# A change to a kernel

A Trainium2 kernel in Tile for eight cores. Each change is traced through the code before it is run; then its result is given, and at the end why.

## The inputs

From the reference program:

~~~python
D_MODEL = 1024
BATCH = 1
SEQ = 1024
DEPTH = 1
D_MIX = D_MODEL
HEAD_DIM = 128
GM_HEADS = 4
GM_WIDTH = GM_HEADS * HEAD_DIM
GM_CHUNK = 128
DN_HEADS = 4
DN_DK = 128
DN_DV = 128
DN_KEY = DN_HEADS * DN_DK
DN_VAL = DN_HEADS * DN_DV
DN_CHUNK = 64
CONV_W = 4
D_IN = 2 * GM_WIDTH + 2 * DN_KEY + 2 * DN_VAL + 2 * DN_HEADS
N_EXPERTS = 32
TOP_K = 4
D_FF = D_MODEL
SWIGLU_LIMIT = 7.0
SWIGLU_ALPHA = 1.702
MOE_BLOCK = 128
EPS = 1e-6
kernel_name = "hymba_gmlp_gdn_moe_layer"
_drawn_inputs = setup_float32
def setup_float32(seed: int = 0) -> dict:
    key = jax.random.key(0)
    ks = jax.random.split(key, 20)
    f32 = jnp.float32
    nrm = lambda k, shape, scale: jax.random.normal(k, shape, f32) * scale
    gain = lambda k, shape: 1.0 + 0.02 * jax.random.normal(k, shape, f32)
    dt = jnp.exp(jax.random.uniform(ks[8], (DEPTH, DN_HEADS), f32, np.log(1e-3), np.log(1e-1)))
    return {
        "x": nrm(ks[0], (BATCH, SEQ, D_MODEL), 1.0),
        "norm_mix_g": gain(ks[1], (DEPTH, D_MODEL)),
        "w_in": nrm(ks[2], (DEPTH, D_MODEL, D_IN), D_MODEL ** -0.5),
        "gm_norm_g": gain(ks[3], (DEPTH, GM_HEADS, HEAD_DIM)),
        "gm_ws": nrm(ks[4], (DEPTH, GM_HEADS, GM_CHUNK, GM_CHUNK), GM_CHUNK ** -0.5),
        "gm_bs": gain(ks[5], (DEPTH, GM_HEADS, GM_CHUNK)),
        "dn_conv_w": nrm(ks[6], (DEPTH, CONV_W, 3 * DN_KEY), CONV_W ** -0.5),
        "dn_a_log": jnp.log(jax.random.uniform(ks[7], (DEPTH, DN_HEADS), f32, 1.0, 16.0)),
        "dn_dt_bias": dt + jnp.log(-jnp.expm1(-dt)),
        "dn_norm_g": gain(ks[9], (DEPTH, DN_DV)),
        "w_out": nrm(ks[10], (DEPTH, D_MIX, D_MODEL), D_MIX ** -0.5),
        "norm_ffn_g": gain(ks[11], (DEPTH, D_MODEL)),
        "router_w": nrm(ks[12], (DEPTH, D_MODEL, N_EXPERTS), D_MODEL ** -0.5),
        "router_b": nrm(ks[13], (DEPTH, N_EXPERTS), 0.01),
        "exp_w_gu": nrm(ks[14], (DEPTH, N_EXPERTS, D_MODEL, 2 * D_FF), D_MODEL ** -0.5),
        "exp_b_gu": nrm(ks[15], (DEPTH, N_EXPERTS, 2 * D_FF), 0.01),
        "exp_w_down": nrm(ks[16], (DEPTH, N_EXPERTS, D_FF, D_MODEL), D_FF ** -0.5),
        "exp_b_down": nrm(ks[17], (DEPTH, N_EXPERTS, D_MODEL), 0.01),
        "final_norm_g": gain(ks[18], (D_MODEL,)),
    }
def setup_float32(seed=0):
    import zlib
    import numpy as np
    out = dict(_drawn_inputs(seed))
    spreads = {}
    factors = {'gm_norm_g': 2.924, 'exp_b_gu': 8.0, 'exp_b_down': 8.0, 'final_norm_g': 2.9}
    for name, (base, spread) in spreads.items():
        noise = np.random.default_rng([zlib.crc32(name.encode()), seed]).standard_normal(out[name].shape)
        drawn = base * np.exp(spread * noise) if base else spread * noise
        out[name] = __import__('jax').numpy.asarray(drawn.astype(out[name].dtype))
    for name, factor in factors.items():
        out[name] = (out[name] * factor).astype(out[name].dtype)
    return out
def setup_inputs():
    return {k: jnp.asarray(v).astype(jnp.bfloat16) for k, v in setup_float32(0).items()}
~~~

## The kernel

This version passes the check below. Parts that the changes do not touch are left out, as marked.

~~~python
import concourse.bass as bass
from concourse import mybir
from concourse.libnrt import PhysicalAddress, get_dma_mask_from_physical, logical_to_physical_core_id
F32 = mybir.dt.float32
BF = mybir.dt.bfloat16
U32 = mybir.dt.uint32
I32 = mybir.dt.int32
AF = mybir.ActivationFunctionType
OP = mybir.AluOpType
PSUM = bass.MemoryType.PSUM
GROUPS = [list(range(8))]
EPS = 1e-6
W = 256
NJ = W // 128
NEARLY = 5
NLATER = 3
TRASH = 1024
WARM = 16
def input_shard_spec():
    ax = ("core_a", "core_b", "hbm")
    return {
        "exp_w_gu": (None, ax, None, None),
        "exp_b_gu": (None, ax, None),
        "exp_w_down": (None, ax, None, None),
    }
def kernel(tc, ins, outs):
    nc = tc.nc
    out = outs[0]
    V, A, G, T, S = nc.vector, nc.scalar, nc.gpsimd, nc.tensor, nc.sync
    pid = nc.partition_id()
    head = pid // 2
    half = pid % 2
    chunk = half * 4 + head
    hn_all = nc.dram_tensor("hn_all", [1024, 1024], BF)
    h1d = nc.dram_tensor("h1d", [128, 1024], F32)
    partial = [nc.dram_tensor(f"partial{n}", [1024 + 256, 512], BF) for n in range(2)]
    const_cm = tc.tile_pool(name="const", bufs=1)
    const = const_cm.__enter__()
    wpool_cm = tc.tile_pool(name="wexp", bufs=5)
    wpool = wpool_cm.__enter__()
    ps_cm = tc.tile_pool(name="ps", bufs=1, space=PSUM)
    psp = ps_cm.__enter__()
    turn = [0]
    def bank(i, shape, dt=F32):
        return psp.tile(shape, dt, name=f"bank{i}", tag=f"bank{i}")
    def ps(shape, dt=F32):
        turn[0] = (turn[0] + 1) % 8
        return bank(turn[0], shape, dt)
    def cst(shape, dt, name):
        return const.tile(shape, dt, name=name, tag=name)
    tables = {"switch": None, "used": []}
    def nosync(first, then):
        tc.add_manual_dep(then.ins, first.ins.name,
                          mybir.DependencyInfo(mybir.DependencyClass.NoSync, mybir.DependencyReason.DATA),
                          reason="activation table")
    def sync(first, then):
        tc.add_manual_dep(then.ins, first.ins.name,
                          mybir.DependencyInfo(mybir.DependencyClass.Sync, mybir.DependencyReason.DATA), reason="order")
    def table(name):
        sw = A.preload_act_table_set(name)
        for u in tables["used"]:
            nosync(u, sw)
        if tables["switch"] is not None:
            nosync(tables["switch"], sw)
        tables["switch"], tables["used"] = sw, []
    def act_fn(*args, **kw):
        r_ = A.activation(*args, **kw)
        nosync(tables["switch"], r_)
        tables["used"].append(r_)
        return r_
    epsc = cst([128, 1], F32, "epsc")
    V.memset(epsc[:], EPS)
    def rsqrt(out_, in_, scale):
        act_fn(out_, in_, AF.Ln, bias=epsc[0:out_.shape[0], :], scale=scale)
        return act_fn(out_, out_, AF.Exp, scale=-0.5)
    mhalf = cst([128, 4], F32, "mhalf")
    G.memset(mhalf[:], -0.5)
    def power(out_, in_):
        return G.tensor_tensor(out_, in_, mhalf[:, 0:in_.shape[1]], OP.pow)
    x = ins["x"]
    w3 = ins["w_in"][0].rearrange("(k p) c -> p k c", p=128)
    S1 = tc.tile_pool(name="s1", bufs=1)
    cur = [S1.__enter__()]
    def sb(shape, dt, name, tag=None, pool=None):
        return (pool or cur[0]).tile(shape, dt, name=name, tag=tag or name)
    mixers = cur[0]
    SE = tc.tile_pool(name="se", bufs=1, side="right")
    early = SE.__enter__()
    def se(shape, dt, name, tag=None):
        return early.tile(shape, dt, name=name, tag=tag or name)
# ... lines 91 to 116 left out
    rows2 = se([12, 128], BF, "rows2")
    S.dma_start(rows2[0:4, :], ins["gm_bs"][0])
    S.dma_start(rows2[4:12, :], ins["norm_ffn_g"][0].rearrange("(k p) -> k p", p=128))
    ones_bf = cst([128, 128], BF, "ones_bf")
# ... lines 121 to 126 left out
    id_bf = cst([128, 128], BF, "id_bf")
    G.affine_select(out=id_bf[:], in_=ones_bf[:], pattern=[[-1, 128]], compare_op=OP.is_equal,
                    fill=0.0, base=0, channel_multiplier=1)
    flag = sb([128, 1], F32, "flag")
# ... lines 131 to 133 left out
    tri = sb([128, 128], BF, "tri")
# ... lines 135 to 137 left out
    G.affine_select(out=tri[:], in_=ones_bf[:], pattern=[[1, 128]], compare_op=OP.is_ge, fill=0.0,
                    base=0, channel_multiplier=-1)
    G.affine_select(out=gtx[:], in_=ones_bf[:], pattern=[[-1, 128]], compare_op=OP.is_ge, fill=0.0,
                    base=-1, channel_multiplier=1)
    pwarm = bank(7, [128, 4, 128])
    vecs = sb([128, 32], F32, "vecs")
# ... lines 144 to 149 left out
    gmix, cw, bs, gffn = vecs[:, 0:8], vecs[:, 8:20], vecs[:, 20:24], vecs[:, 24:32]
    dg = se([128, 3, 4, 128], BF, "dg")
    def diagonals(i):
        for j in range(4):
            G.tensor_scalar(dg[:, i, j, :], id_bf[:], cw[:, 4 * i + j:4 * i + j + 1], 0.5 if i == 1 else None, OP.mult,
                            *([OP.mult] if i == 1 else []))
    for i in (1, 2, 0):
        diagonals(i)
    DD = [sb([128, 2, 2, 128], BF, f"DD{g2}") for g2 in range(2)]
# ... lines 159 to 172 left out
    for c in range(4):
        if c % 2:
            V.scalar_tensor_tensor(sq[:, 1, :], xt[:, c, :], 1.0, xt[:, c, :], OP.mult, OP.mult, accum_out=ss[:, c:c + 1])
        else:
            A.activation(sq[:, 0, :], xt[:, c, :], AF.Square, accum_out=ss[:, c:c + 1])
        rsqrt(rr[:, c:c + 1], ss[:, c:c + 1], 1.0 / 1024)
        V.tensor_scalar(xt[:, c, :], xt[:, c, :], rr[:, c:c + 1], None, OP.mult)
        for k in range(8):
            T.transpose(pt[k // 2][:, k % 2, c, :], xt[:, c, k * 128:(k + 1) * 128], id_bf[:])
        if c % 2:
            for k in range(8):
                to, fr = xT[:, k, c * 128 - 125:c * 128 + 131], pt[k // 2][:, k % 2, c - 1:c + 1, :].rearrange("p c t -> p (c t)")
                if k % 2:
                    A.activation(to, fr, AF.Copy, scale=gmix[:, k:k + 1])
                else:
                    V.tensor_scalar(to, fr, gmix[:, k:k + 1], None, OP.mult)
        if c == 0:
            pth = bank(6, [128, 8, 4], BF)
            for k in range(8):
                T.transpose(pth[:, k, :], xh[:, k * 128:(k + 1) * 128], id_bf[0:4, 0:4])
            hx = sb([128, 8, 4], F32, "hx")
            V.tensor_copy(hx[:], pth[:])
            hq = sb([128, 8, 4], F32, "hq")
            V.tensor_tensor(hq[:], hx[:], hx[:], OP.mult)
            hqs = sb([128, 4], F32, "hqs")
            V.tensor_reduce(out=hqs[:], in_=hq[:].rearrange("p k t -> p t k"), op=OP.add, axis=mybir.AxisListType.X)
            V.memset(ones_f[:], 1.0)
            pth2 = bank(6, [128, 4])
            T.matmul(pth2[:], lhsT=ones_f[:], rhs=hqs[:], start=True, stop=True)
            rrh = sb([128, 4], F32, "rrh")
            rsqrt(rrh[:], pth2[:], 1.0 / 1024)
            V.tensor_scalar(rrh[:], rrh[:], flag[:, 0:1], None, OP.mult)
            V.tensor_tensor(hx[:], hx[:], gmix[:].unsqueeze(2).to_broadcast([128, 8, 4]), OP.mult)
            V.tensor_tensor(xT[:, :, 0:3], hx[:, :, 0:3], rrh[:, 0:3].unsqueeze(1).to_broadcast([128, 8, 3]), OP.mult)
    for k in range(0, 8, 4):
        S.dma_start(wgm[:, k:k + 4, :], w3[:, k:k + 4, 0:1024])
    ws = se([128, 4, 128], BF, "ws")
    S.dma_start(ws[:], ins["gm_ws"][0].rearrange("h t s -> t h s"))
    gmg = se([128, 512], BF, "gmg")
    S.dma_start(gmg[:], ins["gm_norm_g"].rearrange("o h c -> o (h c)").to_broadcast([128, 512]))
    wout = sb([128, 8, 1024], BF, "wout")
    wo3 = ins["w_out"][0].rearrange("(k p) c -> p k c", p=128)
    for k in range(0, 8, 4):
        S.dma_start(wout[:, k:k + 4, :], wo3[:, k:k + 4, :])
    xo = cst([128, 1024], BF, "xo")
    S.dma_start(xo[:], x[0, bass.ds(chunk * 128, 128), :])
    rw = cst([128, 8, 32], BF, "rw")
    S.dma_start(rw[:], ins["router_w"][0].rearrange("(k p) e -> p k e", p=128))
    rb = cst([128, 32], BF, "rb")
    S.dma_start(rb[:], ins["router_b"][0:1, :].to_broadcast([128, 32]))
    fg = cst([128, 1024], BF, "fg")
    S.dma_start(fg[:], ins["norm_ffn_g"][0:1, :].to_broadcast([128, 1024]))
    bds = cst([32, 1024], BF, "bds")
    S.dma_start(bds[:], ins["exp_b_down"][0])
    bgu_r = cst([64, 128], BF, "bgu_r")
    S.dma_start(bgu_r[:], ins["exp_b_gu"][0].rearrange("e (m p) -> (e m) p", p=128))
    fing = cst([128, 256], BF, "fing")
    for c in range(4):
        S.dma_start(fing[c::4, :], ins["final_norm_g"][c * 256:(c + 1) * 256].rearrange("(o d) -> o d", o=1).to_broadcast([32, 256]))
    wexp = [[None] * 3 for _ in range(4)]
    def expert_part(n):
        e, i = n // 3, n % 3
        if i < 2:
            return ins["exp_w_gu"][0, e].rearrange("(k p) c -> p k c", p=128)[:, :, i * 1024:(i + 1) * 1024]
        return ins["exp_w_down"][0, e].rearrange("(k p) c -> p k c", p=128)
    def load_rows(n, k0, k1, after=None, behind=None):
        e, i = n // 3, n % 3
        if k0 == 0:
            pool = wpool2 if NEARLY <= n < NEARLY + NLATER else wpool
            wexp[e][i] = pool.tile([128, 8, 1024], BF, name="wexp", tag="wexp")
        if after is not None:
            held.append(G.tensor_copy(wexp[e][i][:, k0, 0:1], after))
            if behind is not None:
                nosync(behind, held[-1])
        load = S.dma_start(wexp[e][i][:, k0:k1, :], expert_part(n)[:, k0:k1, :])
        if streaming[0]:
            if len(queued) > 1:
                sync(queued[-2], load)
            if queued:
                nosync(queued[-1], load)
            queued.append(load)
    streaming = [False]
    held = []
    queued = []
    def load_expert_part(n, after=None, behind=None):
        for k in (0, 4):
            load_rows(n, k, k + 4, after, behind)
    for n in range(2):
        load_expert_part(n)
    aexp = sb([128, 4], F32, "aexp")
    act_fn(aexp[:], alog[:], AF.Exp)
    hv = sb([128, 2], F32, "hv")
    V.tensor_scalar(hv[:, 0:1], aexp[:, bass.ds(head, 1)], -1.0, None, OP.mult)
    V.tensor_copy(hv[:, 1:2], dtb[:, bass.ds(head, 1)])
    pab = bank(4, [128, 4, 8])
    for c in range(4):
# ... lines 269 to 275 left out
    tg = sb([128, 2, 4, 128], BF, "tg")
    pa_, pb_ = (pab[:, :, bass.ds(head + 4 * i, 1)].rearrange("p c a -> p (c a)") for i in range(2))
    V.tensor_scalar(sp[:], pa_, hv[:, 1:2], None, OP.add)
    V.tensor_scalar(sp2[:, 4:8], pb_, -1.0, 80.0, OP.mult, OP.min)
# ... lines 280 to 287 left out
    V.tensor_copy(ghb[:, 0, :], gg[:])
    trib = tri[:].unsqueeze(1).to_broadcast([128, 4, 128])
    V.tensor_tensor(tg[:, 0], trib, ghb[:, 0, :].unsqueeze(2).to_broadcast([128, 4, 128]), OP.mult)
    V.tensor_tensor(ghb[:, 1, :], gg[:], ghb[:, 0, :], OP.subtract)
    V.tensor_tensor(tg[:, 1], trib, ghb[:, 1, :].unsqueeze(2).to_broadcast([128, 4, 128]), OP.mult)
    pd = bank(0, [128, 4, 128])
    for i in range(2):
        T.matmul(pd[:], lhsT=gtx[:], rhs=tg[:, i], start=(i == 0), stop=(i == 1))
    pgc = bank(2, [128, 8])
    for i in range(2):
        T.matmul(pgc[:, 0:4], lhsT=tri[:], rhs=ghb[:, i, :], start=(i == 0), stop=(i == 1))
    for i in range(2):
        T.matmul(pgc[:, 4:8], lhsT=ones_bf[:], rhs=ghb[:, i, :], start=(i == 0), stop=(i == 1))
    dec = sb([128, 4, 128], F32, "dec")
    act_fn(dec[:], pd[:], AF.Exp)
# ... lines 303 to 308 left out
    for i in range(2):
        T.matmul(pgr[:], lhsT=ones_bf[:], rhs=tg[:, i], start=(i == 0), stop=(i == 1))
    egr = sb([128, 4, 128], F32, "egr")
    act_fn(egr[:], pgr[:], AF.Exp)
# ... lines 313 to 318 left out
    def project(i, b0, b1):
        pp = [bank(b0, [128, 260]), bank(b1, [128, 256])]
        for h, (lo, hi) in enumerate(halves):
            for k in range(8):
                T.matmul(pp[h][:, 0:hi - lo], lhsT=wqkv[:, k, i, :], rhs=xT[:, k, lo:hi], start=(k == 0), stop=(k == 7))
            if h:
                V.tensor_copy(pre[:, i, lo:hi], pp[h][:, 0:hi - lo])
            else:
                A.activation(pre[:, i, lo:hi], pp[h][:, 0:hi - lo], AF.Copy)
    def convolve(i, pc, h):
        hs = slice(h * 256, (h + 1) * 256)
        for j in range(4):
            T.matmul(pc[:, hs], lhsT=dg[:, i, j, :], rhs=pre[:, i, h * 256 + j:h * 256 + j + 256], start=(j == 0), stop=(j == 3))
        return hs
    def squares(i, pn, h):
        hs = slice(h * 256, (h + 1) * 256)
        V.tensor_tensor(sqk[:, hs], act[:, i, hs], act[:, i, hs], OP.mult)
        for c in (2 * h, 2 * h + 1):
            T.matmul(pn[:, c:c + 1], lhsT=sqk[:, c * 128:(c + 1) * 128], rhs=ones_bf[:, 0:1], start=True, stop=True)
    project(1, 5, 6)
    pck = bank(7, [128, 512])
# ... lines 340 to 343 left out
    LT = sb([128, 4, 128], BF, "LT")
    for h in range(2):
        hs = convolve(1, pck, h)
        act_fn(thk[:, hs], pck[:, hs], AF.Tanh)
        V.scalar_tensor_tensor(kT[:, hs], thk[:, hs], 1.0, pck[:, hs], OP.add, OP.mult)
        squares(1, pn, h)
        c2 = slice(2 * h, 2 * h + 2)
        for c in (2 * h, 2 * h + 1):
            T.matmul(pG[:, c, :], lhsT=kT[:, c * 128:(c + 1) * 128], rhs=kT[:, c * 128:(c + 1) * 128], start=True, stop=True)
        V.tensor_scalar(rden[:, c2], pn[:, c2], EPS, None, OP.add)
        V.reciprocal(dd[:, c2], rden[:, c2])
# ... lines 355 to 357 left out
    def even(ap, s_, w=0):
        return ap.rearrange("p c (b w f) -> p c b w f", w=2, f=s_)[:, :, :, w, :]
    for li in range(7):
        s_ = 1 << li
        for g2 in range(2):
# ... lines 363 to 368 left out
            for c in range(2):
                T.matmul(p_t4[:, c], lhsT=LT[:, 2 * g2 + c, :], rhs=De[:, c], start=True, stop=True)
            for c in range(2):
                V.tensor_tensor(Te[:, c], p_t4[:, c], lvl[:, li, :].rearrange("p (b f) -> p b f", f=s_), OP.mult)
# ... lines 373 to 375 left out
            elif li < 6:
                for c in range(2):
                    T.matmul(pD4[0][:, c], lhsT=id_bf[:], rhs=De[:, c], start=True, stop=False)
                    T.matmul(pD4[0][:, c], lhsT=Dt[:, c, :], rhs=Te[:, c], start=False, stop=True)
                A.activation(De, pD4[0], AF.Copy)
            for c in range(2):
                T.matmul(pD4[1][:, c], lhsT=id_bf[:], rhs=Do[:, c], start=True, stop=False)
                T.matmul(pD4[1][:, c], lhsT=Tn[:, c, :], rhs=Do[:, c], start=False, stop=True)
            A.activation(Do, pD4[1], AF.Copy)
    rk = sb([128, 4], F32, "rk")
    nk = sb([128, 4], F32, "nk")
# ... lines 387 to 391 left out
    decm = sb([128, 4, 128], F32, "decm")
    G.tensor_tensor(decm[:], dec[:], tri[:].unsqueeze(1).to_broadcast([128, 4, 128]), OP.mult)
    rhs = sb([128, 4, 256], BF, "rhs")
    ak = sb([128, 4, 256], BF, "ak")
    pk = bank(5, [128, 4, 128], BF)
    for c in range(4):
        T.transpose(pk[:, c, :], kT[:, c * 128:(c + 1) * 128], id_bf[:])
    for c in range(4):
        V.tensor_scalar(rhs[:, c, 0:128], pk[:, c, :], eg[:, c:c + 1], None, OP.mult)
# ... lines 401 to 404 left out
    for h in range(2):
        hs = convolve(2, pcv, h)
        act_fn(vT[:, hs], pcv[:, hs], AF.Silu)
    pv2 = bank(4, [128, 4, 128], BF)
    for c in range(4):
        T.transpose(pv2[:, c, :], vT[:, c * 128:(c + 1) * 128], id_bf[:])
    for c in range(4):
        V.tensor_scalar(rhs[:, c, 128:256], pv2[:, c, :], nk[:, c:c + 1], None, OP.mult)
    project(0, 6, 4)
    pcq = bank(7, [128, 512])
    for h in range(2):
        hs = convolve(0, pcq, h)
        act_fn(qT[:, hs], pcq[:, hs], AF.Silu)
    pA = bank(6, [128, 4, 128])
    for c in range(4):
        T.matmul(pA[:, c, :], lhsT=kT[:, c * 128:(c + 1) * 128], rhs=qT[:, c * 128:(c + 1) * 128], start=True, stop=True)
        V.scalar_tensor_tensor(ak[:, c, 0:128], pA[:, c, :], rk[:, c:c + 1], decm[:, c, :], OP.mult, OP.mult)
    qd = egr
    G.tensor_tensor(qd[:], qT.rearrange("p (c t) -> p c t", t=128), egr[:], OP.mult)
    pz = bank(5, [128, 4, 128])
    for c in range(4):
        for k in range(8):
            T.matmul(pz[:, c, :], lhsT=xT[:, k, 3 + c * 128:131 + c * 128], rhs=wz[:, k, :], start=(k == 0), stop=(k == 7))
    zg = sb([128, 4, 128], F32, "zg")
    act_fn(zg[:], pz[:], AF.Silu)
    dngf = sb([128, 128], F32, "dngf")
    G.tensor_scalar(dngf[:], dng[:], 1.0, None, OP.mult)
    G.tensor_tensor(zg[:], zg[:], dngf[:].unsqueeze(1).to_broadcast([128, 4, 128]), OP.mult)
    pnq = bank(4, [128, 4])
    for h in range(2):
        squares(0, pnq, h)
    sig = sb([128, 4], F32, "sig")
    V.tensor_scalar(sig[:], pnq[:], EPS, 128.0, OP.add, OP.mult)
    power(sig[:], sig[:])
    mixT = sb([128, 8, 128], BF, "mixT")
    rwf = sb([128, 8, 32], F32, "rwf")
    gst = {}
    def gmlp():
        gb = se([128, 8, 512], BF, "gb", "xt")
        xTo = gb[:, 6:8, :].rearrange("p a (k t) -> p (a k) t", t=128)
        G.tensor_copy(xTo, xT[:, :, bass.ds(head * 128 + 3, 128)])
        gu_, gv_, gsq, vn = (gb[:, i, :] for i in range(4))
        wsT = gb[:, 4, :].rearrange("p (h t) -> p h t", t=128)
        table("gelu_and_others")
        pv = bank(7, [128, 512])
        for k in range(8):
            T.matmul(pv[:], lhsT=xTo[:, k, :], rhs=wgm[:, k, 512:1024], start=(k == 0), stop=(k == 7))
        act_fn(gv_, pv[:], AF.Gelu)
        pu = bank(5, [128, 512])
        for k in range(8):
            T.matmul(pu[:], lhsT=xTo[:, k, :], rhs=wgm[:, k, 0:512], start=(k == 0), stop=(k == 7))
        act_fn(gu_, pu[:], AF.Gelu)
        gss = sb([128, 4], F32, "gss")
        G.tensor_tensor(gsq, gv_, gv_, OP.mult)
        V.tensor_reduce(out=gss[:], in_=gsq.rearrange("p (h c) -> p h c", c=128), op=OP.add, axis=mybir.AxisListType.X)
        table("natural_log_exp_and_others")
        rsqrt(gss[:], gss[:], 1.0 / 128)
        gst.update(gb=gb, gss=gss)
    bgu = cst([128, 64], F32, "bgu")
    def gmlp_tail(behind):
        gb, gss = gst["gb"], gst["gss"]
        gu_, gv_, gsq, vn = (gb[:, i, :] for i in range(4))
        wsT = gb[:, 4, :].rearrange("p (h t) -> p h t", t=128)
        for h in range(4):
            hs = slice(h * 128, (h + 1) * 128)
            nosync(behind, V.scalar_tensor_tensor(vn[:, hs], gv_[:, hs], gss[:, h:h + 1], gmg[:, hs], OP.mult, OP.mult))
        vecs2_ps = bank(0, [128, 12], BF)
        T.transpose(vecs2_ps[:], rows2[:], id_bf[0:12, 0:12])
        nosync(behind, V.tensor_copy(vecs[:, 20:32], vecs2_ps[:]))
        pw = bank(4, [128, 4, 128], BF)
        for h in range(4):
            T.transpose(pw[:, h, :], ws[:, h, :], id_bf[:])
        nosync(behind, V.tensor_tensor(wsT, pw[:], tri[:].unsqueeze(1).to_broadcast([128, 4, 128]), OP.mult))
        G.tensor_tensor(rwf[:], rw[:], gffn[:].unsqueeze(2).to_broadcast([128, 8, 32]), OP.mult)
        pg = bank(0, [128, 4, 128])
        for h in range(4):
            T.matmul(pg[:, h, :], lhsT=wsT[:, h, :], rhs=vn[:, h * 128:(h + 1) * 128], start=True, stop=True)
        mixa = gb[:, 5, :].rearrange("p (h c) -> p h c", c=128)
        for h in range(4):
            V.scalar_tensor_tensor(mixa[:, h, :], pg[:, h, :], bs[:, h:h + 1], gu_[:, h * 128:(h + 1) * 128], OP.add, OP.mult)
        pm = bank(3, [128, 4, 128], BF)
        for h in range(4):
            T.transpose(pm[:, h, :], mixa[:, h, :], id_bf[:])
        A.activation(mixT[:, 0:4, :], pm[:], AF.Copy)
        bgu_ps = bank(7, [128, 64], BF)
        T.transpose(bgu_ps[:], bgu_r[:], id_bf[0:64, 0:64])
        nosync(behind, V.tensor_copy(bgu[:], bgu_ps[:]))
        bup = bgu[:].rearrange("p (e i m) -> p e i m", e=4, i=2)[:, :, 1, :]
        V.tensor_scalar(bup, bup, 1.0, None, OP.add)
    G.tensor_copy(id_f[:], id_bf[:])
    wu = sb([128, 4, 256], BF, "wu")
    Q = sb([128, 4, 128], BF, "Q")
    MT = sb([128, 4, 128], BF, "MT")
    st = sb([128, 5, 128], BF, "st")
    ph = sb([128, 4, 128], BF, "ph")
    V.memset(st[:, 0, :], 0.0)
    for c in range(4):
        pwu = bank(c, [128, 256])
        T.matmul(pwu[:], lhsT=DD[c // 2][:, 1, c % 2, :], rhs=rhs[:, c, :], start=True, stop=True)
        A.activation(wu[:, c, :], pwu[:], AF.Copy, scale=sc[:, c:c + 1])
    for c in range(4):
        pq = bank(c, [128, 256])
        T.matmul(pq[:], lhsT=wu[:, c, 0:128], rhs=ak[:, c, :], start=True, stop=True)
        V.scalar_tensor_tensor(MT[:, c, :], id_f[:], eg[:, 4 + c:5 + c], pq[:, 128:256], OP.mult, OP.subtract)
        V.tensor_tensor(Q[:, c, :], qd[:, c, :], pq[:, 0:128], OP.subtract)
        pst = bank(4, [128, 128])
        T.matmul(pst[:], lhsT=ak[:, c, 128:256], rhs=wu[:, c, 128:256], start=True, stop=(c == 0))
        if c:
            T.matmul(pst[:], lhsT=MT[:, c, :], rhs=st[:, c, :], start=False, stop=True)
        A.activation(st[:, c + 1, :], pst[:], AF.Copy)
    st_all = sb([128, 8, 128], BF, "st_all", "tg")
    with tc.collective(replica_groups=GROUPS, shared_outs=[st_all[:]], sems=1) as cc:
        (recv,) = cc.sems
        inc = cc.remote_dma_broadcast_einops(st_all[:], st[:, 4, :], remote_sem=recv, repeat="R p f -> S p R f")
        cc.wait_inc(recv, inc, acquire=[st_all[:]])
    R = sb([128, 4, 128], BF, "R", "LT")
    po = bank(6, [128, 4, 128])
    for c in range(4):
        T.matmul(po[:, c, :], lhsT=ak[:, c, 0:128], rhs=wu[:, c, 128:256], start=(c == 0), stop=False)
        T.matmul(po[:, c, :], lhsT=Q[:, c, :], rhs=st[:, c, :], start=False, stop=False)
    for c in range(1, 4):
        if c == 1:
            G.tensor_copy(ph[:, 0, :], id_bf[:])
        pp = bank(1, [128, 128])
        T.matmul(pp[:], lhsT=MT[:, c - 1, :], rhs=ph[:, c - 1, :], start=True, stop=True)
        A.activation(ph[:, c, :], pp[:], AF.Copy)
        pr = bank(2, [128, 128])
        T.matmul(pr[:], lhsT=ph[:, c, :], rhs=Q[:, c, :], start=True, stop=True)
        V.tensor_copy(R[:, c, :], pr[:])
    load_rows(2, 0, 4, st[:, 4, 0:1], cc.last_trigger)
    load_rows(2, 4, 6, st[:, 4, 0:1], cc.last_trigger)
    gmlp()
    snd = sb([128, 4, 2, 128], BF, "snd")
    G.memset(snd[:], 0.0)
    s_in = sb([128, 128], BF, "s_in")
    V.tensor_scalar(s_in[:], st_all[:, bass.ds(head * 2, 1), :].rearrange("p a f -> p (a f)"), flag[:, 0:1], None, OP.mult)
    for c in range(4):
        carried = T.matmul(po[:, c, :], lhsT=(R if c else Q)[:, c, :], rhs=s_in[:], start=False, stop=(c == 3))
    oss = sb([128, 4], F32, "oss")
    osq = sb([128, 4, 128], F32, "osq", "egr")
    A.activation(osq[:, 2:4, :], po[:, 2:4, :], AF.Square)
    V.tensor_reduce(out=oss[:, 2:4], in_=osq[:, 2:4, :], op=OP.add, axis=mybir.AxisListType.X)
    for c in range(2):
        V.tensor_tensor(oss[:, 2:4], oss[:, 2:4], sig[:, 2:4], OP.mult)
        A.activation(osq[:, c, :], po[:, c, :], AF.Square, scale=sig[:, c:c + 1], accum_out=oss[:, c:c + 1])
    rsqrt(oss[:], oss[:], 1.0 / 128)
    V.tensor_tensor(oss[:], oss[:], sig[:], OP.mult)
    for c in range(4):
        sent = V.scalar_tensor_tensor(snd[:, c, bass.ds(half, 1), :], po[:, c, :].unsqueeze(1), oss[:, c:c + 1], zg[:, c, :].unsqueeze(1), OP.mult, OP.mult)
    rcv = sb([128, 8, 128], BF, "rcv", "ak")
    with tc.collective(replica_groups=GROUPS, shared_outs=[rcv[:]], sems=1) as cc:
        (recv,) = cc.sems
        inc = cc.remote_dma_broadcast_einops(rcv[:], snd[:].rearrange("p c a f -> p (c a) f"), remote_sem=recv,
                                             rearrange="R p S f -> S p R f")
        cc.wait_inc(recv, inc, acquire=[rcv[:]])
    gmlp_tail(sent)
    SE.__exit__(None, None, None)
    wpool2_cm = tc.tile_pool(name="wexp2", bufs=NLATER, reuse_waits="tile", side="right")
    wpool2 = wpool2_cm.__enter__()
    SG = tc.tile_pool(name="sg", bufs=1, reuse_waits="tile", side="right")
    cur[0] = SG.__enter__()
    ph1 = [bank(4 + n, [128, 512]) for n in range(2)]
    for n in range(2):
        for k in range(4):
            m_ = T.matmul(ph1[n][:], lhsT=mixT[:, k, :], rhs=wout[:, k, n * 512:(n + 1) * 512], start=(k == 0), stop=False)
            nosync(carried, m_)
    for part in ((2, 6, 8), (3, 0, 4), (3, 4, 8), (4, 0, 4), (4, 4, 8), (5, 0, 2)):
        load_rows(*part, snd[:, 0, 0, 0:1], cc.last_trigger)
    iow = sb([128, 128], F32, "iow")
    nosync(held[-1], G.iota(iow[:], pattern=[[1, 128]], base=0, channel_multiplier=0, allow_small_or_imprecise_dtypes=True))
    iow_b = cst([128, 128], BF, "iow_b")
    nosync(held[-1], G.tensor_copy(iow_b[:], iow[:]))
    pio = cst([128, 1], F32, "pio")
    nosync(held[-1], G.iota(pio[:], pattern=[[0, 1]], base=0, channel_multiplier=1, allow_small_or_imprecise_dtypes=True))
    pio_t = cst([128, NJ], F32, "pio_t")
    for j in range(NJ):
        nosync(held[-1], G.tensor_scalar(pio_t[:, j:j + 1], pio[:], float(TRASH + 128 * j), None, OP.add))
    c3 = cst([128, 8, 4], BF, "c3")
    for q in range(4):
        qp = slice(q * 32, q * 32 + 32)
        nosync(held[-1], G.iota(c3[qp, :, 0], pattern=[[0, 8]], base=0, channel_multiplier=1, allow_small_or_imprecise_dtypes=True))
        nosync(held[-1], G.iota(c3[qp, :, 1], pattern=[[1, 8]], base=8 * q, channel_multiplier=0, allow_small_or_imprecise_dtypes=True))
    nosync(held[-1], G.memset(c3[:, :, 2:4], 1.0))
    ustr = cst([128, 128], BF, "ustr")
    nosync(held[-1], G.affine_select(out=ustr[:], in_=ones_bf[:], pattern=[[1, 128]], compare_op=OP.is_ge, fill=0.0,
                    base=-1, channel_multiplier=-1))
    pair = cst([128, 128], F32, "pair")
    nosync(held[-1], G.memset(pair[:], 1.0))
    pair4 = pair[:].rearrange("p (b f) -> p b f", f=4)
    for sign in (1, -1):
        nosync(held[-1], G.affine_select(out=pair4, in_=pair4, pattern=[[-4 * sign, 32], [0, 4]], compare_op=OP.is_ge, fill=0.0,
                        base=0 if sign > 0 else 3, channel_multiplier=sign))
    mixb = sb([128, 4, 128], BF, "mixb", "MT", mixers)
    V.tensor_copy(mixb[:].unsqueeze(2), rcv[:].rearrange("p (h a) f -> p h a f", a=2)[:, :, bass.ds(half, 1), :])
    pm2 = ps([128, 4, 128], BF)
    for h in range(4):
        T.transpose(pm2[:, h, :], mixb[:, h, :], id_bf[:])
    V.tensor_copy(mixT[:, 4:8, :], pm2[:])
    h1 = cst([128, 1024], F32, "h1")
    hs2 = cst([128, 2], F32, "hs2")
    hss = cst([128, 1], F32, "hss")
    hsq = sb([128, 1024], BF, "hsq", "dec", mixers)
    hT = sb([128, 8, 128], F32, "hT")
    for n in range(2):
        for k in range(4, 8):
            T.matmul(ph1[n][:], lhsT=mixT[:, k, :], rhs=wout[:, k, n * 512:(n + 1) * 512], start=False, stop=(k == 7))
    for n in range(2):
        ns = slice(n * 512, (n + 1) * 512)
        V.tensor_tensor(h1[:, ns], ph1[n][:], xo[:, ns], OP.add)
        A.activation(hsq[:, ns], h1[:, ns], AF.Square, accum_out=hs2[:, n:n + 1])
        pht = ps([128, 4, 128])
        for k in range(4):
            T.transpose(pht[:, k, :], h1[:, (4 * n + k) * 128:(4 * n + k + 1) * 128], id_f[:])
        A.activation(hT[:, 4 * n:4 * n + 4, :], pht[:], AF.Copy)
    V.tensor_tensor(hss[:], hs2[:, 0:1], hs2[:, 1:2], OP.add)
    rsqrt(hss[:], hss[:], 1.0 / 1024)
# ... lines 621 to 623 left out
    for k in range(8):
        T.matmul(plg[:], lhsT=hT[:, k, :], rhs=rwf[:, k, :], start=(k == 0), stop=(k == 7))
    lg = sb([128, 32], F32, "lg")
    V.scalar_tensor_tensor(lg[:], plg[:], hss[:], rb[:], OP.mult, OP.add)
    m8 = sb([128, 8], F32, "m8")
    V.max(out=m8[:], in_=lg[:])
# ... lines 630 to 633 left out
    V.match_replace(out=rest[:], in_to_replace=m8[:], in_values=lg[:], imm_value=-3.0e38)
# ... lines 635 to 655 left out
    gT = cst([32, 128], BF, "gT")
    A.activation(gT[:], pgt[:], AF.Copy)
    SG.__exit__(None, None, None)
    S1.__exit__(None, None, None)
    turn[0] = 7
    M0 = tc.tile_pool(name="route", bufs=1, reuse_waits="tile")
    mcur = [M0.__enter__()]
    def mb(shape, dt, name):
        return mcur[0].tile(shape, dt, name=name, tag=name)
    glx = mb([128, 8, 4], F32, "glx")
    glg = mb([128, 8, 4], F32, "glg")
    dinv = mb([128, 8], F32, "dinv")
    V.tensor_copy(glx[:], g_all[:, :, bass.ds(pid * 4, 4)])
    mk = mb([128, 8, 4], BF, "mk")
    V.tensor_scalar(mk[:], glx[:], 0.0, None, OP.is_gt)
    V.tensor_reduce(out=dinv[:], in_=g_all[:], op=OP.add, axis=mybir.AxisListType.X)
    V.reciprocal(dinv[:], dinv[:])
    ppos = ps([128, 8, 4])
    T.matmul(ppos[:], lhsT=ustr[:], rhs=mk[:], start=True, stop=False)
    for t in range(7):
        T.matmul(ppos[:, t + 1:8, :], lhsT=ones_bf[:], rhs=mk[:, t:t + 1, :].to_broadcast([128, 7 - t, 4]),
                 start=False, stop=(t == 6))
    pcnt = ps([128, 4])
    for t in range(8):
        T.matmul(pcnt[:], lhsT=ones_bf[:], rhs=mk[:, t, :], start=(t == 0), stop=(t == 7))
    nj1 = mb([128, 8, 4], F32, "nj1")
    pos = mb([128, 8, 4], F32, "pos")
    V.tensor_scalar(nj1[:], ppos[:], 128.0, None, OP.is_ge)
    V.scalar_tensor_tensor(pos[:], nj1[:], -128.0, ppos[:], OP.mult, OP.add)
    RR = mb([128, 8, 4, NJ, 4], BF, "RR")
    rsel = mb([128, 8, 4, NJ], F32, "rsel")
    V.tensor_tensor(rsel[:, :, :, 1], nj1[:], mk[:], OP.mult)
    V.tensor_tensor(rsel[:, :, :, 0], mk[:], rsel[:, :, :, 1], OP.subtract)
    G.tensor_tensor(glg[:], glx[:], dinv[:].unsqueeze(2).to_broadcast([128, 8, 4]), OP.mult)
    for j in range(NJ):
        G.tensor_tensor(RR[:, :, :, j, 0:3], rsel[:, :, :, j:j + 1].to_broadcast([128, 8, 4, 3]),
                        c3[:, :, 0:3].unsqueeze(2).to_broadcast([128, 8, 4, 3]), OP.mult)
        G.tensor_tensor(RR[:, :, :, j, 3], rsel[:, :, :, j], glg[:], OP.mult)
    cnt = mb([128, 4], F32, "cnt")
# ... lines 695 to 697 left out
    M1 = tc.tile_pool(name="moe", bufs=1, reuse_waits="tile")
    mp = M1.__enter__()
    mcur[0] = mp
    M2 = tc.tile_pool(name="moe2", bufs=2, reuse_waits="tile")
    mp2 = M2.__enter__()
    P = mb([128, 8, 4, 128], BF, "P")
# ... lines 704 to 709 left out
    def route(e):
        psl = ps([128, NJ, 4])
        for t in range(8):
            sel = V.tensor_scalar(P[:, t, e, :], iow_b[:], pos[:, t, e:e + 1], None, OP.is_equal)
            if e > 1:
                nosync(turned_in[0], sel)
            m_ = T.matmul(psl[:], lhsT=P[:, t, e, :], rhs=RR[:, t, e], start=(t == 0), stop=(t == 7))
        routed.append(m_)
        V.tensor_copy(sl[:, e], psl[:])
        V.scalar_tensor_tensor(idf[:, e, :, 0], sl[:, e, :, 1], 32.0, sl[:, e, :, 0], OP.mult, OP.add)
# ... lines 720 to 722 left out
        V.tensor_copy(idx[:, e], idf[:, e])
        return V.tensor_scalar(hg[:, e], sl[:, e, :, 3], 1.0 / 1.702, None, OP.mult)
    sh = lambda eng, ap, i: ap.shape_from_register(eng.shape_register(i))
    gb_ = [mb([128, W], BF, f"g_{i}") for i in range(3)]
# ... lines 727 to 730 left out
    table("silu_and_others")
    A.activation(yT[:].rearrange("p m (a f) -> p (m a) f", f=128), ones_bf[:].unsqueeze(1).to_broadcast([128, 8 * NJ, 128]), AF.Copy, scale=0.0)
    for t_ in ub_ + sb_:
        A.activation(t_[:].rearrange('p (a f) -> p a f', f=128), ones_bf[:].unsqueeze(1).to_broadcast([128, NJ, 128]), AF.Copy, scale=0.0)
    Xg, XT, HT = {}, {}, {}
    def gather(e):
        for j in range(NJ):
            Xg[e, j] = mp2.tile([128, 1024], BF, name="Xg", tag="Xg", bufs=4)
            g_ = G.indirect_dma_start(out=Xg[e, j][:], out_offset=None, in_=hn_all[:, :],
                                      in_offset=bass.IndirectOffsetOnAxis(ap=idx[:, e, j, 0:1].bitcast(U32), axis=0))
        return g_
    turned_in = [None]
    def turn_in(e):
        XT[e] = mp2.tile([128, 8, W], BF, name="XT", tag="XT")
        for j in range(NJ):
            px = [ps([128, 4, 128], BF) for _ in range(2)]
            for k in range(8):
                T.transpose(px[k // 4][:, k % 4, :], Xg[e, j][:, k * 128:(k + 1) * 128], id_bf[:])
            cp = V.tensor_copy(XT[e][:, 0:4, j * 128:(j + 1) * 128], px[0][:])
            if vlast[0] is not None:
                nosync(vlast[0], cp)
            A.activation(XT[e][:, 4:8, j * 128:(j + 1) * 128], px[1][:], AF.Copy)
        turned_in[0] = cp
    def gate_up(e, m):
        if m == 0:
# ... lines 756 to 758 left out
            HT[e] = mp2.tile([128, 8, W], BF, name="HT", tag="HT")
# ... lines 760 to 764 left out
        g_, u_, s_ = gb_[m % 3], ub_[m % 3], sb_[m % 3]
        g1 = V.tensor_scalar(sh(V, g_[:], e), sh(V, pgu[0][:], e), bgu[:, e * 16 + m:e * 16 + m + 1], 7.0, OP.add, OP.min)
        if vlast[0] is not None:
            nosync(vlast[0], g1)
        vlast[0] = g1
        u1 = A.activation(sh(A, u_[:], e), sh(A, pgu[1][:], e), AF.Identity, bias=bgu[:, e * 16 + 8 + m:e * 16 + 9 + m])
        s1 = act_fn(sh(A, s_[:], e), sh(A, g_[:], e), AF.Silu, scale=1.702)
        if alast[0] is not None:
# ... lines 773 to 778 left out
    def product(e, m):
        u_ = ub_[m % 3]
        nosync(vlast[0], V.tensor_scalar(sh(V, u_[:], e), sh(V, u_[:], e), 8.0, -6.0, OP.min, OP.max))
        vlast[0] = V.tensor_tensor(HT[e][:, m, :], u_[:], sb_[m % 3][:], OP.mult)
    def down(e, ms):
        py = {m: ps([128, W]) for m in ms}
        for k in list(range(6)) + [6, 7]:
            for m in ms:
                T.matmul(sh(T, py[m][:], e), lhsT=wexp[e][2][:, k, m * 128:(m + 1) * 128], rhs=sh(T, HT[e][:, k, :], e),
                         start=(k == 0), stop=(k == 7))
        for m in ms:
            A.activation(sh(A, yT[:, m, :], e), sh(A, py[m][:], e), AF.Copy)
    turned, turned_v = [None], [None]
    def keep_clock(n, after):
        pwarm = ps([128, 4, 128])
        for i in range(n):
            w_ = T.matmul(pwarm[:], lhsT=ones_bf[:], rhs=ones_bf[:].unsqueeze(1).to_broadcast([128, 4, 128]), start=True, stop=True)
            if after is not None:
                nosync(after, w_)
        return w_
    def turn_out(e, n):
        for j in range(NJ):
            pt = ps([128, 4, 128], BF)
            for k in range(4):
                turned[0] = T.transpose(pt[:, k, :], yT[:, 2 * n + k + k // 2 * 2, j * 128:(j + 1) * 128], id_bf[:])
            ysb = mp2.tile([128, 512], BF, name="ysb", tag="ysb", bufs=4)
            if j:
                A.activation(ysb[:], pt[:].rearrange("p k f -> p (k f)"), AF.Copy, scale=hg[:, e, j:j + 1])
            else:
                turned_v[0] = V.tensor_scalar(ysb[:], pt[:].rearrange("p k f -> p (k f)"), hg[:, e, j:j + 1], None, OP.mult)
            sc_ = G.indirect_dma_start(out=partial[n][:, :], out_offset=bass.IndirectOffsetOnAxis(ap=idx[:, e, j, 1:2].bitcast(U32), axis=0),
                                       in_=ysb[:], in_offset=None, compute_op=OP.add)
            if j == 0:
                first = sc_
            else:
                tc.declare_no_dep(sc_.ins, first.ins, reason="distinct rows")
        return sc_
    def further_rounds():
        F1 = tc.tile_pool(name="over", bufs=1)
        fp = F1.__enter__()
        F2 = tc.tile_pool(name="over2", bufs=2)
        fq = F2.__enter__()
        def fb(shape, dt, name):
            return fp.tile(shape, dt, name="o_" + name, tag=name)
# ... lines 823 to 829 left out
        r4 = fb([128, 8, 4, 4], BF, "r4")
        V.tensor_tensor(r4[:, :, :, 0:3], mk[:].unsqueeze(3).to_broadcast([128, 8, 4, 3]),
                        c3[:, :, 0:3].unsqueeze(2).to_broadcast([128, 8, 4, 3]), OP.mult)
        V.tensor_tensor(r4[:, :, :, 3], mk[:], glg[:], OP.mult)
        pe = fb([128, NJ, 8], F32, "pe")
# ... lines 835 to 841 left out
        XTo = mp2.tile([128, 8, 256], BF, name="XT", tag="XT")
        HTo = mp2.tile([128, 8, 256], BF, name="HT", tag="HT")
        go, uo, so = gb_[0], ub_[0], sb_[0]
        with tc.For_i(0, 4) as e:
            rounds = nc.values_load(nri[0:1, bass.ds(e, 1)], min_val=1, max_val=1024 // W)
            with tc.For_i(1, rounds) as _:
                V.tensor_scalar(posr[:, :, bass.ds(e, 1)], posr[:, :, bass.ds(e, 1)], -float(W), None, OP.add)
                for j in range(NJ):
                    V.tensor_scalar(pe[:, j, :].unsqueeze(2), posr[:, :, bass.ds(e, 1)], -128.0 * j, None, OP.add)
                V.tensor_copy(r4e[:].unsqueeze(2), r4[:, :, bass.ds(e, 1), :])
                V.tensor_copy(be[:], bgu[:, bass.ds(e * 16, 16)])
                for j in range(NJ):
                    pso = ps([128, 4])
# ... lines 855 to 864 left out
                for j in range(NJ):
                    xg = fq.tile([128, 1024], BF, name="o_xg", tag="xg")
# ... lines 867 to 872 left out
                with tc.For_i(0, 8) as m:
                    pgu = ps([128, 2, W])
                    for i in range(2):
                        wt = fq.tile([128, 8, 1, 128], BF, name="o_wt", tag="wt")
# ... lines 877 to 883 left out
                with tc.For_i(0, 8) as m:
                    wt = fq.tile([128, 8, 1, 128], BF, name="o_wt", tag="wt")
# ... lines 886 to 890 left out
                for n in range(2):
                    for j in range(NJ):
# ... lines 893 to 895 left out
                        yo = fq.tile([128, 512], BF, name="o_y", tag="y")
# ... lines 897 to 914 left out
    V.tensor_reduce(out=over[:], in_=cnt[:], op=OP.max, axis=mybir.AxisListType.X)
# ... lines 916 to 927 left out
    for e in range(4):
        for m in range(8):
            gate_up(e, m)
            if m in (1, 3) and e:
                first = turn_out(e - 1, m // 2)
                if e == 2 and m == 3:
                    f_all = wpool.tile([128, 8, 4, 256], BF, name="wexp", tag="wexp")
# ... lines 935 to 950 left out
        if e == 3:
            pieces = wpool.tile([128, 4, 8, 256], BF, name="pieces", tag="wexp")
# ... lines 953 to 973 left out
    fin = wpool.tile([128, 4, 256], F32, name="fin", tag="wexp")
# ... lines 975 to 984 left out
    chains = {}
    def chain(k, ins_):
        if k in chains:
            nosync(chains[k], ins_)
        chains[k] = ins_
    def scaled(q):
        chain("T", T.matmul(pss[:, q:q + 1], lhsT=pair[:], rhs=fs[:, q:q + 1], start=True, stop=True))
        chain("A", act_fn(fss[:, q:q + 1], pss[:, q:q + 1], AF.Ln, bias=epsc[:], scale=1.0 / 1024))
        chain("A", act_fn(fss[:, q:q + 1], fss[:, q:q + 1], AF.Exp, scale=-0.5))
        chain("V", V.tensor_scalar(fo[:, q, :], fin[:, q, :], fss[:, q:q + 1], None, OP.mult))
# ... lines 995 to 1000 left out
        chain("V", V.tensor_tensor(fin[:, q, :], pf[q][:], fing[:], OP.mult))
# ... lines 1002 to 1005 left out
        to = PhysicalAddress.from_phys(phys[0], node_id=arm.node_id_4)
# ... lines 1007 to 1027 left out
~~~

## The check

Each version is built for the chip and then run in the instruction-level simulator with its race detector on. The run must end, and the outputs must be finite and agree with the reference within bounds. A version can fail by a data race, a semaphore race, a deadlock, NaN or inf, wrong values, a read of memory that it has not written, or a refusal by the build. The simulator fills memory that was never written with NaN and refuses most reads of bytes that still belong to an earlier tile. Tile gives a tile its slot at its first write; tiles of one tag take their slots in the order in which the code first writes them, while other ready work may be reordered; a deadlock over slots is found when the kernel is built. The race detector takes semaphore waits and drains, with what follows from them, as order. Queue order serves between TensorE's matmuls and transposes, except in the row-tile case below; on another engine it does not order a compute instruction's write after an earlier compute instruction's read, whatever the distance. It also counts as data races, when nothing orders them, two engines on one PSUM bank and 32-partition quadrant, reads included; two matmuls from different row tiles of one tiling mode into one bank and quadrant; and two Pool instructions in which different Q7 cores both read or both write the same 16 partitions, the cores being counted from each operand's start partition. A wait on an engine's compute instruction covers its earlier compute instructions. Most reads of SBUF or PSUM bytes last written under another tensor's name are refused, padding included.

## Change 1, to the kernel above

~~~diff
--- before.py
+++ after.py
@@ -461,36 +461,47 @@
         rsqrt(gss[:], gss[:], 1.0 / 128)
         gst.update(gb=gb, gss=gss)
     bgu = cst([128, 64], F32, "bgu")
-    def gmlp_tail(behind):
+    def gmlp_parts():
         gb, gss = gst["gb"], gst["gss"]
         gu_, gv_, gsq, vn = (gb[:, i, :] for i in range(4))
         wsT = gb[:, 4, :].rearrange("p (h t) -> p h t", t=128)
-        for h in range(4):
+        G.tensor_tensor(rwf[:], rw[:], gffn[:].unsqueeze(2).to_broadcast([128, 8, 32]), OP.mult)
+        def vectors():
+            vecs2_ps = bank(0, [128, 12], BF)
+            in_order("T", T.transpose(vecs2_ps[:], rows2[:], id_bf[0:12, 0:12]))
+            pw = bank(4, [128, 4, 128], BF)
+            for h in range(4):
+                in_order("T", T.transpose(pw[:, h, :], ws[:, h, :], id_bf[:]))
+            bgu_ps = bank(7, [128, 64], BF)
+            in_order("T", T.transpose(bgu_ps[:], bgu_r[:], id_bf[0:64, 0:64]))
+            in_order("V", V.tensor_copy(vecs[:, 20:32], vecs2_ps[:]))
+            in_order("V", V.tensor_tensor(wsT, pw[:], tri[:].unsqueeze(1).to_broadcast([128, 4, 128]), OP.mult))
+            in_order("V", V.tensor_copy(bgu[:], bgu_ps[:]))
+            bup = bgu[:].rearrange("p (e i m) -> p e i m", e=4, i=2)[:, :, 1, :]
+            in_order("V", V.tensor_scalar(bup, bup, 1.0, None, OP.add))
+        def normed(h):
             hs = slice(h * 128, (h + 1) * 128)
-            nosync(behind, V.scalar_tensor_tensor(vn[:, hs], gv_[:, hs], gss[:, h:h + 1], gmg[:, hs], OP.mult, OP.mult))
-        vecs2_ps = bank(0, [128, 12], BF)
-        T.transpose(vecs2_ps[:], rows2[:], id_bf[0:12, 0:12])
-        nosync(behind, V.tensor_copy(vecs[:, 20:32], vecs2_ps[:]))
-        pw = bank(4, [128, 4, 128], BF)
-        for h in range(4):
-            T.transpose(pw[:, h, :], ws[:, h, :], id_bf[:])
-        nosync(behind, V.tensor_tensor(wsT, pw[:], tri[:].unsqueeze(1).to_broadcast([128, 4, 128]), OP.mult))
-        G.tensor_tensor(rwf[:], rw[:], gffn[:].unsqueeze(2).to_broadcast([128, 8, 32]), OP.mult)
-        pg = bank(0, [128, 4, 128])
-        for h in range(4):
-            T.matmul(pg[:, h, :], lhsT=wsT[:, h, :], rhs=vn[:, h * 128:(h + 1) * 128], start=True, stop=True)
-        mixa = gb[:, 5, :].rearrange("p (h c) -> p h c", c=128)
-        for h in range(4):
-            V.scalar_tensor_tensor(mixa[:, h, :], pg[:, h, :], bs[:, h:h + 1], gu_[:, h * 128:(h + 1) * 128], OP.add, OP.mult)
-        pm = bank(3, [128, 4, 128], BF)
-        for h in range(4):
-            T.transpose(pm[:, h, :], mixa[:, h, :], id_bf[:])
-        A.activation(mixT[:, 0:4, :], pm[:], AF.Copy)
-        bgu_ps = bank(7, [128, 64], BF)
-        T.transpose(bgu_ps[:], bgu_r[:], id_bf[0:64, 0:64])
-        nosync(behind, V.tensor_copy(bgu[:], bgu_ps[:]))
-        bup = bgu[:].rearrange("p (e i m) -> p e i m", e=4, i=2)[:, :, 1, :]
-        V.tensor_scalar(bup, bup, 1.0, None, OP.add)
+            in_order("V", V.scalar_tensor_tensor(vn[:, hs], gv_[:, hs], gss[:, h:h + 1], gmg[:, hs], OP.mult, OP.mult))
+        def spatial():
+            gst["pg"] = bank(0, [128, 4, 128])
+            for h in range(4):
+                in_order("T", T.matmul(gst["pg"][:, h, :], lhsT=wsT[:, h, :], rhs=vn[:, h * 128:(h + 1) * 128], start=True, stop=True))
+        def gated():
+            mixa = gb[:, 5, :].rearrange("p (h c) -> p h c", c=128)
+            for h in range(4):
+                in_order("V", V.scalar_tensor_tensor(mixa[:, h, :], gst["pg"][:, h, :], bs[:, h:h + 1], gu_[:, h * 128:(h + 1) * 128],
+                                                     OP.add, OP.mult))
+            pm = bank(3, [128, 4, 128], BF)
+            for h in range(4):
+                in_order("T", T.transpose(pm[:, h, :], mixa[:, h, :], id_bf[:]))
+            A.activation(mixT[:, 0:4, :], pm[:], AF.Copy)
+        return vectors, normed, spatial, gated
+    ordered = {}
+    def in_order(k, ins_):
+        if k in ordered:
+            nosync(ordered[k], ins_)
+        ordered[k] = ins_
+        return ins_
     G.tensor_copy(id_f[:], id_bf[:])
     wu = sb([128, 4, 256], BF, "wu")
     Q = sb([128, 4, 128], BF, "Q")
@@ -537,27 +548,42 @@
     snd = sb([128, 4, 2, 128], BF, "snd")
     G.memset(snd[:], 0.0)
     s_in = sb([128, 128], BF, "s_in")
-    V.tensor_scalar(s_in[:], st_all[:, bass.ds(head * 2, 1), :].rearrange("p a f -> p (a f)"), flag[:, 0:1], None, OP.mult)
-    for c in range(4):
-        carried = T.matmul(po[:, c, :], lhsT=(R if c else Q)[:, c, :], rhs=s_in[:], start=False, stop=(c == 3))
+    vectors, normed, spatial, gated = gmlp_parts()
+    in_order("V", V.tensor_scalar(s_in[:], st_all[:, bass.ds(head * 2, 1), :].rearrange("p a f -> p (a f)"), flag[:, 0:1], None, OP.mult))
+    for c in range(4):
+        in_order("T", T.matmul(po[:, c, :], lhsT=(R if c else Q)[:, c, :], rhs=s_in[:], start=False, stop=(c == 3)))
+    pheat = bank(1, [128, 4, 128])
+    def heat(n):
+        for _ in range(n):
+            in_order("T", T.matmul(pheat[:], lhsT=ones_bf[:], rhs=ones_bf[:].unsqueeze(1).to_broadcast([128, 4, 128]),
+                                   start=True, stop=True))
+    vectors()
+    heat(9)
     oss = sb([128, 4], F32, "oss")
     osq = sb([128, 4, 128], F32, "osq", "egr")
+    normed(0)
     A.activation(osq[:, 2:4, :], po[:, 2:4, :], AF.Square)
-    V.tensor_reduce(out=oss[:, 2:4], in_=osq[:, 2:4, :], op=OP.add, axis=mybir.AxisListType.X)
+    in_order("V", V.tensor_reduce(out=oss[:, 2:4], in_=osq[:, 2:4, :], op=OP.add, axis=mybir.AxisListType.X))
     for c in range(2):
-        V.tensor_tensor(oss[:, 2:4], oss[:, 2:4], sig[:, 2:4], OP.mult)
+        in_order("V", V.tensor_tensor(oss[:, 2:4], oss[:, 2:4], sig[:, 2:4], OP.mult))
         A.activation(osq[:, c, :], po[:, c, :], AF.Square, scale=sig[:, c:c + 1], accum_out=oss[:, c:c + 1])
+    for h in range(1, 4):
+        normed(h)
+    spatial()
+    heat(8)
     rsqrt(oss[:], oss[:], 1.0 / 128)
-    V.tensor_tensor(oss[:], oss[:], sig[:], OP.mult)
+    in_order("V", V.tensor_tensor(oss[:], oss[:], sig[:], OP.mult))
     for c in range(4):
         sent = V.scalar_tensor_tensor(snd[:, c, bass.ds(half, 1), :], po[:, c, :].unsqueeze(1), oss[:, c:c + 1], zg[:, c, :].unsqueeze(1), OP.mult, OP.mult)
+        in_order("V", sent)
+    gated()
+    heat(2)
     rcv = sb([128, 8, 128], BF, "rcv", "ak")
     with tc.collective(replica_groups=GROUPS, shared_outs=[rcv[:]], sems=1) as cc:
         (recv,) = cc.sems
         inc = cc.remote_dma_broadcast_einops(rcv[:], snd[:].rearrange("p c a f -> p (c a) f"), remote_sem=recv,
                                              rearrange="R p S f -> S p R f")
         cc.wait_inc(recv, inc, acquire=[rcv[:]])
-    gmlp_tail(sent)
     SE.__exit__(None, None, None)
     wpool2_cm = tc.tile_pool(name="wexp2", bufs=NLATER, reuse_waits="tile", side="right")
     wpool2 = wpool2_cm.__enter__()
@@ -567,7 +593,7 @@
     for n in range(2):
         for k in range(4):
             m_ = T.matmul(ph1[n][:], lhsT=mixT[:, k, :], rhs=wout[:, k, n * 512:(n + 1) * 512], start=(k == 0), stop=False)
-            nosync(carried, m_)
+            in_order("T", m_)
     for part in ((2, 6, 8), (3, 0, 4), (3, 4, 8), (4, 0, 4), (4, 4, 8), (5, 0, 2)):
         load_rows(*part, snd[:, 0, 0, 0:1], cc.last_trigger)
     iow = sb([128, 128], F32, "iow")
~~~

### Trace

1. The diff, hunk by hunk.
 - Hunk 1: `gmlp_tail(behind)` becomes `gmlp_parts()`, which issues `G.tensor_tensor(rwf[:], rw[:], gffn[:]...)` in its body and returns four closures. `vectors` uses banks 0, 4, 7 and writes `vecs[:, 20:32]`, `wsT`, `bgu`; `normed(h)` writes `vn`; `spatial` uses bank 0; `gated` uses bank 3 and writes `mixT[:, 0:4]`. `in_order(k, ins_)` adds NoSync chains for "T" and "V".
 - Hunk 2: the parts are interleaved with the `s_in`, `po`, `oss` and `snd` work. `pheat` takes bank 1, and `heat(9)`, `heat(8)`, `heat(2)` add 19 matmuls. The call after the collective goes.
 - Hunk 3: `nosync(carried, m_)` becomes `in_order("T", m_)`.

2. Names. `in_order` is defined after `gmlp_parts`, but before the call `vectors, normed, spatial, gated = gmlp_parts()`, so the closures find it. `gst["gb"]` and `gst["gss"]` are set by `gmlp()`, called just above. `carried` has no printed use left. `sent` is assigned before `in_order("V", sent)`. Nothing here is undefined.

3. Can the T chain and V chain wait on each other?
 - T order: four `po` matmuls, 1 + 4 + 1 transposes, 9 heat, 4 `pg` matmuls, 8 heat, 4 `pm` transposes, 2 heat, 8 `ph1` matmuls.
 - V order: `s_in`, `vecs` copy, `wsT`, `bgu` copy, `bup`, `normed(0)`, reduce, two `oss` multiplies, `normed(1..3)`, final `oss` multiply, four `snd` writes, four `mixa` writes.
 - First trip: `po` needs `s_in`, which heads V; the copies need the six transposes, which come after `po`. Middle: `pg` needs `wsT` and all four `vn`; these need T only through the transposes and `po`, both earlier. Last: the `pm` transposes need `mixa`, which needs `pg`, earlier on T.
 - ScalarE's squares need `po`, and the `rsqrt` of `oss` needs the squares and the V multiplies before it. Every edge points backwards, so no cycle appears.

4. PSUM banks. Bank 0: `vecs2_ps` is read by the copy, then `pg` takes the slot; the copy is second on V while `pg` needs V's later `vn`, so the slot frees. Bank 4: `pw` follows `pst`, whose last ScalarE read makes `st[:, 4]`; `ph1[0]` takes bank 4 after the `wsT` write. Bank 7: `bgu_ps` follows `pv`, read by Gelu. Bank 1: `pheat` follows `pp`, read by ScalarE into `ph[:, 3]`. Bank 3: `pm` follows `pq` for c = 3. Each reuse goes through a tile release, which carries the semaphores.

5. Is `pheat` legal? Output [128, 4, 128] fp32 is 2048 bytes, one bank; the moving operand is 512 columns, the matmul limit. The 19 writes all come from TensorE with the same full-array tile, whose matmuls the Trainium skill's TensorE page says complete in program order. Nothing reads the bank as `pheat`, and `start=True` overwrites each time. It closes.

6. Does the `po` group survive? Its four last matmuls still use `start=False` in bank 6, and no added matmul writes bank 6. By the PSUM page of the Trainium skill, a first matmul clears bits only in its own bank, so the heat and transposes in banks 0, 1, 3, 4, 7 leave the bits of bank 6. The sums hold.

7. The SE buffers: `rows2`, `ws`, `gmg`, `gb` live in the pool that `SE.__exit__` closes. All four parts are issued before that line in the new text. No use comes after the pool.

8. Who writes each operand of the moved `rwf` line before it?
 - `gffn` is `vecs[:, 24:32]`, by `gmix, cw, bs, gffn = vecs[:, 0:8], vecs[:, 8:20], vecs[:, 20:24], vecs[:, 24:32]`.
 - The printed writer of these columns is `V.tensor_copy(vecs[:, 20:32], vecs2_ps[:])`, where `vecs2_ps` transposes `rows2`: rows 0 to 3 from `gm_bs`, rows 4 to 11 from `norm_ffn_g`. Row 4 + k becomes column 24 + k.
 - Before: in `gmlp_tail` the copy stands above the `G.tensor_tensor(rwf...)` line, so a read-after-write wait puts GpSimd behind VectorE.
 - After: the `rwf` line runs in the body of `gmlp_parts()`, called before `in_order("V", ...s_in...)`, while the copy is issued only by `vectors()`, after the `po` matmuls.

9. Could the dependency tracker still set the right order? Dependencies follow the traced order of accesses. The multiply is traced first, so the pair becomes a write after a read: the copy into columns 20:32 waits for the multiply. That forces the wrong order on every schedule; `in_order` covers only T and V.

10. Could columns 24:32 have been filled earlier? Lines 144 to 149 are left out; they must supply columns 0:20, since `gmix` and `cw` are used long before. The gain arrives through `rows2`, whose only printed transpose is the one in `vectors()`, so nothing printed writes 24:32 earlier. `vecs` is a tile of the `s1` pool with its own tag, entered first on its side, so no earlier tile's bytes are expected there: the bytes are simply unwritten.

11. Following it: `rwf[:, k, :] = rw[:, k, :] * vecs[:, 24 + k]` with k = 0..7 reads 8 unwritten fp32 words on each of 128 partitions, at the first GpSimd multiply of `gmlp_parts`. The simulator has NaN there, so all of `rwf` would be NaN, and then `plg`, `lg` and the routing. The failing access is the read itself.

12. The other moved reads. `bs = vecs[:, 20:24]` is read in `gated()`, after `vectors()`, so it is safe. `tri`, `id_bf` and `ones_bf` are written early. `bgu_r` and `gmg` come by DMAs issued earlier, and tracking makes their readers wait. `rw` likewise.

13. Weighing: steps 3 to 7 close the chains, banks and pools. Step 8 leaves one fault, certain on every schedule: `gffn` is read before its only printed write. It is met before any output. It should surface as a read of never-written memory; the NaN it carries into `rwf` is the same fault one step later, so E is the nearest alternative. If hidden lines had put something finite there, wrong router weights would be possible, but the print does not suggest it. The forecast is a failure by reading unwritten bytes.

Verdict before the run: it reads memory that it has not written, or goes out of bounds (chance of passing: 4 in 100).

### Result

The version read memory that it had not written, or went out of bounds.

~~~text
concourse.bass_interp.WorkerFailure: Worker process crashed during simulation: 1 (exit code 1), 2 (exit code 1), 3 (exit code 1), 4 (exit code 1), 5 (exit code 1), 6 (exit code 1), 7 (exit code 1), 8 (exit code 1)
Worker 1 raised RuntimeError: Attempt to read data for sbuf tensor vecs_173 (id: 30) accessed memory that's uninitialized
(The other workers' errors are in this exception's `raised`, and on stderr.)
~~~

## Trying a fix

Step 8 found this fault. The message's `vecs_173` is the `vecs` tile whose columns 24:32 are `gffn`. The repair must issue the `rwf` multiply after `V.tensor_copy(vecs[:, 20:32], vecs2_ps[:])`; `vectors()` is the place, since the interleaving then stays whole.

~~~diff
--- before.py
+++ after.py
@@ -466,5 +466,4 @@
         gu_, gv_, gsq, vn = (gb[:, i, :] for i in range(4))
         wsT = gb[:, 4, :].rearrange("p (h t) -> p h t", t=128)
-        G.tensor_tensor(rwf[:], rw[:], gffn[:].unsqueeze(2).to_broadcast([128, 8, 32]), OP.mult)
         def vectors():
             vecs2_ps = bank(0, [128, 12], BF)
@@ -476,4 +475,5 @@
             in_order("T", T.transpose(bgu_ps[:], bgu_r[:], id_bf[0:64, 0:64]))
             in_order("V", V.tensor_copy(vecs[:, 20:32], vecs2_ps[:]))
+            G.tensor_tensor(rwf[:], rw[:], gffn[:].unsqueeze(2).to_broadcast([128, 8, 32]), OP.mult)
             in_order("V", V.tensor_tensor(wsT, pw[:], tri[:].unsqueeze(1).to_broadcast([128, 4, 128]), OP.mult))
             in_order("V", V.tensor_copy(bgu[:], bgu_ps[:]))
~~~

The multiply is now traced after the copy that writes `gffn`, so Tile makes GpSimd wait for VectorE, and `rwf` gets finite values. GpSimd now waits behind the `po` matmuls and the `vecs2_ps` transpose, none of which needs `rwf`, so no cycle appears. No tile or bank is added. The remaining risk is a fault in the T or V chains or the bank reuse that the stopped run never reached; steps 3 to 7 find none, so a pass is likely. Chance of passing: 85 in 100.

The patched version passed the check.

The run confirms that issuing the `rwf` multiply after the copy is enough, with the T and V chains, the 19 heat matmuls and the interleaving kept; it was not run on a chip. The patch cures the fault and adds no order beyond what the data needs. It gives up only the multiply's place ahead of the `s_in` work, which was never valid. Removing the line from the body and adding it in `vectors()` were tested together.

## Why change 1 failed

In straight-line code Tile orders a read behind a write only when the write is traced first, so where a line stands in the traced program decides which value it reads. Before the change the copy stood above the multiply in `gmlp_tail`, and that order gave the wait.

A chip would be harmed too (not run): the multiply would scale the router weights by whatever SBUF held there, and `rwf` feeds the router logits.

The trace in hindsight. The forecast was right. Step 8 decided it, by setting the moved `rwf` line against the only printed writer of `vecs[:, 24:32]`; step 9 showed that tracking then fixes the wrong order. Step 10 gives one false reason: the `s1` pool is not entered first on its side, since `const` and `wexp` are entered before it, also without `side="right"`. Its conclusion stands, because both of those pools are still open and so share no bytes with `vecs`. Step 10 also inferred that the left-out lines 144 to 149 do not fill columns 24:32; the message names `vecs` but no columns, and together with the patch, which moves only the reader of columns 24:32, it settles that. The patched version keeps the chains, the heat matmuls and the interleaving, so its pass bears out steps 3 to 7 in the simulator. The trace named no second fault, and the patched run met none.

To carry over. When a block is split into closures, place each line at the call that runs it: a line left in the enclosing body runs at the call that makes the closures, and a line inside a closure runs where that closure is called. Every slice of a tile that a line reads, aliases such as `gffn` included, should be written by a line traced before it.
